# A change to a kernel

A Trainium2 kernel in Tile for eight cores. Each change is traced through the code before it is run; then its result is given, and at the end why.

## The inputs

From the reference program:

~~~python
D_MODEL = 1024
BATCH = 1
SEQ = 256
DEPTH = 2
CHUNK = 64
N_PREV_CHUNKS = 8
BAND = (N_PREV_CHUNKS + 1) * CHUNK
BAND_PAD = N_PREV_CHUNKS * CHUNK
D_CONV = D_MODEL // 2
D_ATT = D_MODEL - D_CONV
D_MIX = D_CONV + D_ATT
HEAD_DIM = 64
N_HEADS = D_ATT // HEAD_DIM
CONV_WIDTH = 31
MAX_REL = 128
N_REL = 2 * MAX_REL + 1
D_IN_COLS = 2 * D_CONV + 3 * D_ATT
D_FF_DENSE = 2816
N_EXPERTS = 8
TOP_K = 2
D_FF_EXPERT = 3584
N_DENSE = (DEPTH + 1) // 2
N_MOE = DEPTH // 2
EPS = 1e-6
NEG_INF = -1e30
kernel_name = "hybrid_conformer_chunkattn_moe_adaln"
_drawn_inputs = setup_float32
def setup_float32(seed: int = 0) -> dict:
    key = jax.random.key(0)
    ks = jax.random.split(key, 24)
    f32 = jnp.float32
    def nrm(k, shape, scale):
        return jax.random.normal(k, shape, f32) * scale
    return {
        "x": nrm(ks[0], (BATCH, SEQ, D_MODEL), 1.0),
        "c": nrm(ks[1], (BATCH, D_MODEL), 1.0),
        "w_ada": nrm(ks[2], (DEPTH, D_MODEL, 6 * D_MODEL), 0.5 * D_MODEL ** -0.5),
        "b_ada": nrm(ks[3], (DEPTH, 6 * D_MODEL), 0.02),
        "norm_mix_g": 1.0 + nrm(ks[4], (DEPTH, D_MODEL), 0.02),
        "norm_ffn_g": 1.0 + nrm(ks[5], (DEPTH, D_MODEL), 0.02),
        "w_in": nrm(ks[6], (DEPTH, D_MODEL, D_IN_COLS), D_MODEL ** -0.5),
        "w_out": nrm(ks[7], (DEPTH, D_MIX, D_MODEL), D_MIX ** -0.5),
        "conv_w": nrm(ks[8], (DEPTH, CONV_WIDTH, 1, D_CONV), CONV_WIDTH ** -0.5),
        "conv_b": nrm(ks[9], (DEPTH, D_CONV), 0.02),
        "conv_ln_g": 1.0 + nrm(ks[10], (DEPTH, D_CONV), 0.02),
        "conv_ln_b": nrm(ks[11], (DEPTH, D_CONV), 0.02),
        "q_norm_g": 1.0 + nrm(ks[12], (DEPTH, HEAD_DIM), 0.02),
        "k_norm_g": 1.0 + nrm(ks[13], (DEPTH, HEAD_DIM), 0.02),
        "rel_bias": nrm(ks[14], (DEPTH, N_HEADS, N_REL), 0.5),
        "ffn_w_gate": nrm(ks[15], (N_DENSE, D_MODEL, D_FF_DENSE), D_MODEL ** -0.5),
        "ffn_w_up": nrm(ks[16], (N_DENSE, D_MODEL, D_FF_DENSE), D_MODEL ** -0.5),
        "ffn_w_down": nrm(ks[17], (N_DENSE, D_FF_DENSE, D_MODEL), D_FF_DENSE ** -0.5),
        "moe_w_router": nrm(ks[18], (N_MOE, D_MODEL, N_EXPERTS), D_MODEL ** -0.5),
        "moe_b_router": nrm(ks[19], (N_MOE, N_EXPERTS), 0.01),
        "moe_w_gate": nrm(ks[20], (N_MOE, N_EXPERTS, D_MODEL, D_FF_EXPERT), D_MODEL ** -0.5),
        "moe_w_up": nrm(ks[21], (N_MOE, N_EXPERTS, D_MODEL, D_FF_EXPERT), D_MODEL ** -0.5),
        "moe_w_down": nrm(ks[22], (N_MOE, N_EXPERTS, D_FF_EXPERT, D_MODEL), D_FF_EXPERT ** -0.5),
    }
def setup_float32(seed=0):
    import zlib
    import numpy as np
    out = dict(_drawn_inputs(seed))
    spreads = {}
    factors = {'norm_mix_g': 8.0,
     'norm_ffn_g': 2.881,
     'conv_b': 4.939,
     'conv_ln_g': 5.16,
     'conv_ln_b': 8.0,
     'q_norm_g': 8.0,
     'k_norm_g': 8.0,
     'moe_b_router': 3.891}
    for name, (base, spread) in spreads.items():
        noise = np.random.default_rng([zlib.crc32(name.encode()), seed]).standard_normal(out[name].shape)
        drawn = base * np.exp(spread * noise) if base else spread * noise
        out[name] = __import__('jax').numpy.asarray(drawn.astype(out[name].dtype))
    for name, factor in factors.items():
        out[name] = (out[name] * factor).astype(out[name].dtype)
    return out
def setup_inputs():
    return {k: jnp.asarray(v).astype(jnp.bfloat16) for k, v in setup_float32(0).items()}
~~~

## The kernel

This version passes the check below. Parts that the changes do not touch are left out, as marked.

~~~python
from concourse import mybir
import concourse.bass as bass
BF = mybir.dt.bfloat16
FH = mybir.dt.float16
F32 = mybir.dt.float32
ACTF = mybir.ActivationFunctionType
ALU = mybir.AluOpType
AX = mybir.AxisListType
CORES = ("core_a", "core_b", "hbm")
G = [list(range(8))]
EPS = 1e-6
C = 112
FB = 512
NB = 7
NA = 3
def input_shard_spec():
    return {
        "c": (None, CORES),
        "w_ada": (None, CORES, None),
        "conv_w": (None, None, None, CORES),
        "conv_b": (None, CORES),
        "conv_ln_g": (None, CORES),
        "conv_ln_b": (None, CORES),
        "rel_bias": (None, CORES, None),
        "ffn_w_gate": (None, None, CORES),
        "ffn_w_up": (None, None, CORES),
        "ffn_w_down": (None, CORES, None),
        "moe_w_gate": (None, CORES, None, None),
        "moe_w_up": (None, CORES, None, None),
        "moe_w_down": (None, CORES, None, None),
    }
def kernel(tc, ins, outs):
    nc = tc.nc
    V, A, T, P, SP = nc.vector, nc.scalar, nc.tensor, nc.gpsimd, nc.sync
    from contextlib import ExitStack
    with ExitStack() as es:
        pool = es.enter_context(tc.sbuf_pool(name="main", bufs=1))
        moe = es.enter_context(tc.sbuf_pool(name="moe", bufs=1))
        pp = es.enter_context(tc.psum_pool(name="ps", bufs=1))
        dpool = es.enter_context(tc.tile_pool(name="dr", bufs=1, space=bass.MemoryType.DRAM))
        early_cm = tc.sbuf_pool(name="early", bufs=1)
        early = early_cm.__enter__()
        def mk(p, shape, dt, name, **kw):
            return p.tile(shape, dt, name=name, **kw)
        def mm(n=512):
            return pp.tile([128, n], F32, name="mm", tag="mm", bufs=4)
        def sm(shape, dt=F32):
            return pp.tile(shape, dt, name="sm", tag="sm", bufs=2)
        es.enter_context(tc.manual_schedule(engines={mybir.EngineType.PE, mybir.EngineType.DVE, mybir.EngineType.Activation}))
        c_t = mk(pool, [128, 1], BF, "c_t")
        A.dma_start(out=c_t[:], in_=ins["c"].rearrange("o p -> p o"))
        A.preload_act_table_set("natural_log_exp_and_others")
        adat = [mk(moe, sh, BF, f"ada{i}", tag=tg, bufs=NA) for i, (sh, tg) in enumerate((([128, 8, FB], "moe_w_gate"), ([128, 8, FB], "moe_w_up"), ([128, 4, 1024], "wd")))]
        adaf = [t[:].rearrange("p a b -> p (a b)") for t in adat]
        def ada(l, j):
            i = l * 6 + j
            return adaf[i // 4][:, (i % 4) * 1024:(i % 4) * 1024 + 1024]
        wq = []
        def wdma(out, in_, depth=3):
            d = SP.dma_start(out=out, in_=in_)
            if len(wq) >= depth:
                tc.add_manual_dep(d.ins, wq[-depth], mybir.DependencyInfo(mybir.DependencyClass.Sync, mybir.DependencyReason.DATA), reason="pace")
            wq.append(d.ins.name)
            return d
        SP.dma_start(out=adaf[0][:, 0:2048], in_=ins["w_ada"][0, :, 0:2048])
        x_sb = mk(early, [128, 2, 1024], BF, "x_sb", tag="xs4", bufs=1)
# ... lines 67 to 70 left out
        A.dma_start(out=gn[:, 0], in_=ins["norm_mix_g"].rearrange("l (p k) -> p l k", k=8))
        A.dma_start(out=b_ada[:, 0], in_=ins["b_ada"][0].rearrange("(j p k) -> p j k", j=6, k=8))
        ident = mk(pool, [128, 128], BF, "ident")
        V.memset(ident[:], 1.0)
        P.affine_select(out=ident[:], in_=ident[:], pattern=[[-1, 128]], compare_op=ALU.is_equal, fill=0.0, base=0, channel_multiplier=1)
# ... lines 76 to 84 left out
        V.tensor_copy(idf[:], ident[:])
        idh = mk(pool, [128, 128], FH, "idh")
        V.tensor_copy(idh[:], ident[:])
        id2 = mk(pool, [128, 64], BF, "id2")
        V.tensor_tensor(out=id2[:], in0=ident[:, 0:64], in1=ident[:, 64:128], op=ALU.add)
# ... lines 90 to 98 left out
        for t, v in ((flip, 1.0), (ustr, 1.0), (onesd, 1.0 / 1024), (ones1, 1.0), (ones8, 1.0 / 512)):
            V.memset(t[:], v)
        zz = [mk(pool, [128, 288], FH, f"zz{l}") for l in range(2)]
        for l in range(2):
            V.memset(zz[l][:], 0.0)
# ... lines 104 to 107 left out
        def load_win(l):
            v = ins["w_in"][l].rearrange("(p k) (j c) -> p k j c", k=8, j=5)
            for k in range(8):
                wdma(win[l][:, k], v[:, k, :, bass.ds(pid * 64, 64)], 4)
        def load_wo(l):
            v = ins["w_out"][l].rearrange("(h c) d -> h c d", h=2)
            for h in range(2):
                SP.dma_start(out=wo[l][h * 64:h * 64 + 64, :], in_=v[h, bass.ds(pid * 64, 64), :])
        ext = mk(dpool, [2, 384], BF, "ext")
        bias = [mk(pool, [128, 2, 256], BF, f"bias{l}") for l in range(2)]
        def read_bias(l):
            for m in range(2):
                n = 128 * (m + 1)
                o = l * 384 + 128 - 128 * m
                base = ext[:, :]
                ap = bass.AP(tensor=base.tensor, offset=base.offset + o, ap=[[1, 128], [1, n]])
                SP.dma_start(out=bias[l][:, m, 0:n], in_=ap)
        load_win(0)
        cbv = mk(pool, [64, 3, 2], BF, "cbv")
        qkg = mk(pool, [64, 2, 2], BF, "qkg")
        for i, nm in enumerate(("conv_b", "conv_ln_g", "conv_ln_b")):
            SP.dma_start(out=cbv[:, i], in_=ins[nm].rearrange("l p -> p l"))
        SP.dma_start(out=qkg[:, 0], in_=ins["q_norm_g"].rearrange("l p -> p l"))
# ... lines 131 to 144 left out
        FT = [(0, 128), (128, 128), (256, 96)]
        for i, (o, n) in enumerate(FT):
            wdma(fd[0:n, i, :], ins["ffn_w_down"][0, o:o + n, :])
        load_win(1)
# ... lines 149 to 151 left out
        SP.dma_start(out=wr[:], in_=ins["moe_w_router"][0].rearrange("(p k) e -> p k e", k=8))
        SP.dma_start(out=br[:], in_=ins["moe_b_router"][0:1, :].broadcast_to([32, 8]))
        def load_moe(p, b, wg, wu, wd, nbuf, depth=3):
            for lst, nm in ((wg, "moe_w_gate"), (wu, "moe_w_up")):
                t = mk(p, [128, 8, FB], BF, f"{nm}{b}", tag=nm, bufs=nbuf)
                v = ins[nm][0, 0].rearrange("(p k) f -> p k f", k=8)
                for k in range(0, 8, 2):
                    wi = wdma(t[:, k:k + 2, :], v[:, k:k + 2, b * FB:b * FB + FB], depth)
                    if b == NA and k == 0 and nm == "moe_w_gate":
                        tc.add_manual_dep(wi.ins, cmi.ins.name, mybir.DependencyInfo(mybir.DependencyClass.Sync, mybir.DependencyReason.DATA), reason="after")
# ... lines 162 to 170 left out
        def rsqrt(out, in_, scale=1.0):
            n = out.shape[0]
            A.activation(out=out, in_=in_, func=ACTF.Ln, scale=scale, bias=epst[0:n, :])
            A.activation(out=out, in_=out, func=ACTF.Exp, scale=-0.5)
        def sig(tmp, g, scale=1.0, bias=None):
            n = tmp.shape[0]
            A.activation(out=tmp, in_=g, func=ACTF.Relu, bias=c80[0:n, :] if bias is None else bias, scale=scale)
            A.activation(out=tmp, in_=tmp, func=ACTF.Exp, scale=-1.0, bias=c80[0:n, :])
            A.activation(out=tmp, in_=tmp, func=ACTF.Ln, bias=1.0)
            A.activation(out=tmp, in_=tmp, func=ACTF.Exp, scale=-1.0)
        def gate(out, g, mul, tmp):
            sig(tmp, g)
            V.tensor_tensor(out=out, in0=mul, in1=tmp, op=ALU.mult)
        def spin(n):
            junk = pp.tile([128, 512], F32, name="junk", tag="acc1", bufs=1)[:].rearrange("p (a b) -> p a b", a=4)
            for i in range(n):
                T.matmul(junk, lhsT=ident[:], rhs=ident[:].unsqueeze(1).broadcast_to([128, 4, 128]), start=(i == 0), stop=(i == n - 1))
        cth = mk(pool, [128, 1], F32, "cth")
        cf = mk(pool, [128, 1], F32, "cf")
# ... lines 190 to 192 left out
        V.tensor_tensor(out=cact[:, 1:2], in0=cf[:], in1=cact[:, 0:1], op=ALU.subtract)
        modv = mk(pool, [128, 2, 6, 8], F32, "modv")
        def ada_mm(cols):
            ps = sm([128, len(cols) * 8, 2])
            for i, (l, j) in enumerate(cols):
                w = ada(l, j).rearrange("p (q k) -> p k q", k=8)
                for k in range(8):
                    T.matmul(ps[:, i * 8 + k, :], lhsT=w[:, k, :], rhs=cact[:], start=True, stop=True)
            return ps
        def ada_send(ps, n, tag):
            src = mk(pool, [128, n * 8], F32, f"msrc{tag}")
            V.tensor_reduce(out=src[:], in_=ps[:], axis=AX.X, op=ALU.add)
            dst = mk(pool, [128, 8, n * 8], F32, f"mdst{tag}")
            with tc.collective(replica_groups=G, shared_outs=[dst[:]], sems=1, stream=f"m{tag}") as cc:
                inc = cc.remote_dma_broadcast_einops(dst[:], src[:], remote_sem=cc.sems[0], repeat="R p f -> S p R f")
                cc.wait_inc(cc.sems[0], inc, acquire=[dst[:]])
            return dst
        def mod_sum(dst, l, j0, nj, off):
            s = modv[:, l, j0:j0 + nj, :].rearrange("p j k -> p (j k)")
            V.tensor_reduce(out=s, in_=dst[:, :, off:off + nj * 8].rearrange("p r f -> p f r"), axis=AX.X, op=ALU.add)
            V.tensor_tensor(out=s, in0=s, in1=b_ada[:, l, j0:j0 + nj, :].rearrange("p j k -> p (j k)"), op=ALU.add)
        Ag = mk(pool, [128, 2, 2, 8], F32, "Ag")
        def mk_A(w, l):
            V.scalar_tensor_tensor(out=Ag[:, w, l, :], in0=modv[:, l, 1 + 3 * w, :], scalar=1.0, in1=gn[:, w, l, :], op0=ALU.add, op1=ALU.mult)
# ... lines 217 to 222 left out
        def prep_w2(l):
            return P.tensor_tensor(out=W2[:, l * 16:l * 16 + 16], in0=id2[:].unsqueeze(1).broadcast_to([128, 16, 64]), in1=w2c[:, l * 16:l * 16 + 16].unsqueeze(2).broadcast_to([128, 16, 64]), op=ALU.mult)
        def mask_bias(l):
            V.memset(bias[l][64:128, 0, 64:128], -1e30)
            V.memset(bias[l][64:128, 1, 192:256], -1e30)
        P.affine_select(out=flip[:], in_=flip[:], pattern=[[1, 128]], compare_op=ALU.is_equal, fill=0.0, base=-127, channel_multiplier=1)
        rst = mk(early, [128, 2], F32, "rst")
        sqj = mk(early, [128, 1024], BF, "sqj", tag="sqj", bufs=1)
        for m in range(2):
            A.activation(out=sqj[:], in_=x_sb[:, m, :], func=ACTF.Square, accum_out=rst[:, m:m + 1])
        rsqrt(rst[:], rst[:], 1.0 / 1024)
        xT = mk(early, [128, 8, 256], BF, "xT")
        def xtr(m):
            ps = pp.tile([128, 8, 128], BF, name="mm", tag="mm", bufs=4)
            for k in range(8):
                T.transpose(ps[:, k, :], x_sb[:, m, :].rearrange("p (q k) -> p k q", k=8)[:, k, :], ident[:])
            V.tensor_copy(xT[:, :, m * 128:m * 128 + 128], ps[:])
        xtr(0)
        xtr(1)
        ps = ada_mm([(0, 0), (0, 1)])
# ... lines 243 to 247 left out
        ps = sm([128, 32], BF)
# ... lines 249 to 251 left out
        A.activation(out=rx[:], in_=prx[:], func=ACTF.Copy)
        xn = mk(early, [128, 8, 256], F32, "xn")
        V.tensor_tensor(out=xn[:, 0:6], in0=xT[:, 0:6], in1=prx[:].unsqueeze(1).broadcast_to([128, 6, 256]), op=ALU.mult)
# ... lines 255 to 260 left out
        tc.add_manual_dep(w20.ins, xnp.ins.name, mybir.DependencyInfo(mybir.DependencyClass.NoSync, mybir.DependencyReason.DATA), reason="order")
# ... lines 262 to 276 left out
        def early_small():
            V.tensor_copy(cbf[:], cbv[:])
            V.tensor_scalar(out=c80b[:], in0=cbf[:, 2, :], scalar1=80.0, scalar2=None, op0=ALU.add)
            V.scalar_tensor_tensor(out=gqk[:], in0=qkg[:, 0], scalar=0.125, in1=qkg[:, 1], op0=ALU.mult, op1=ALU.mult)
            own_x()
            P.dma_start(out=gn[:, 1], in_=ins["norm_ffn_g"].rearrange("l (p k) -> p l k", k=8))
            P.dma_start(out=b_ada[:, 1], in_=ins["b_ada"][1].rearrange("(j p k) -> p j k", j=6, k=8))
            w21 = prep_w2(1)
            tc.add_manual_dep(w21.ins, hlp.ins.name, mybir.DependencyInfo(mybir.DependencyClass.NoSync, mybir.DependencyReason.DATA), reason="order")
            P.iota(iot[:], pattern=[[1, C]], base=0, channel_multiplier=0, allow_small_or_imprecise_dtypes=True)
            P.affine_select(out=ustr[:], in_=ustr[:], pattern=[[1, 128]], compare_op=ALU.is_gt, fill=0.0, base=0, channel_multiplier=-1)
        xown = mk(pool, [128, 8, 32], F32, "xown")
        def own_x():
            ps = sm([128, 8, 32], BF)
            for k in range(8):
                T.transpose(ps[:, k, :], xo_sb[:].rearrange("p (q k) -> p k q", k=8)[:, k, :], ident[0:32, 0:32])
            V.tensor_copy(xown[:], ps[:])
        def send_half(src, name, hh):
            dst = mk(pool, [128, 8, 128], FH, f"rcv_{name}{hh}", tag=f"rcv{hh}", bufs=1)
            with tc.collective(replica_groups=G, shared_outs=[dst[:]], sems=1, stream=f"a2a{name}{hh}") as cc:
                inc = cc.remote_dma_broadcast_einops(dst[:], src[:].rearrange("p s k t -> p s (k t)"), remote_sem=cc.sems[0], rearrange="R p S f -> S p R f")
                cc.wait_inc(cc.sems[0], inc, acquire=[dst[:]])
            return dst
        def sum_half(dst):
            ps = mm()
            for r in range(8):
                T.matmul(ps[:, 0:128], lhsT=idh[:], rhs=dst[:, r, :], start=(r == 0), stop=(r == 7))
            return ps
        def snd_tiles(name):
            return [mk(pool, [128, 8, 4, 32], FH, f"snd_{name}{hh}", tag=f"snd{hh}", bufs=1) for hh in range(2)]
        def snd_copy(snd, ps, k, gvec):
            o = snd[k // 4][:, :, k % 4, :]
            src = ps.rearrange("p (s t) -> p s t", s=8)
            if k % 2 == 1:
                V.tensor_scalar(out=o, in0=src, scalar1=gvec[:, k:k + 1], scalar2=None, op0=ALU.mult)
            else:
                A.activation(out=o, in_=src, func=ACTF.Copy, scale=gvec[:, k:k + 1])
        def send_partials(lhs, rhs_list, name, gvec, after=None):
            snd = snd_tiles(name)
            nl = len(rhs_list) - 1
            pss = [mm() for _ in range(4)]
            if nl:
                for k in range(8):
                    for i in range(nl):
                        T.matmul(pss[k // 2][:, k % 2 * 256:k % 2 * 256 + 256], lhsT=lhs(i, k), rhs=rhs_list[i], start=(i == 0 and k % 2 == 0), stop=False, skip_group_check=True)
            dsts = []
            for kk in range(0, 8, 2):
                for k in (kk, kk + 1):
                    ps = pss[k // 2][:, k % 2 * 256:k % 2 * 256 + 256]
                    if nl:
                        T.matmul(ps, lhsT=lhs(nl, k), rhs=rhs_list[nl], start=False, stop=True, skip_group_check=True)
                    else:
                        T.matmul(ps, lhsT=lhs(0, k), rhs=rhs_list[0], start=(k == kk), stop=True, skip_group_check=True)
                for k in (kk, kk + 1):
                    snd_copy(snd, pss[k // 2][:, k % 2 * 256:k % 2 * 256 + 256], k, gvec)
                if kk % 4 == 2:
                    dsts.append(send_half(snd[kk // 4], name, kk // 4))
            if after is not None:
                after()
            return [sum_half(d) for d in dsts]
        def resid(pss):
            for hh, ps in enumerate(pss):
                V.tensor_tensor(out=xown[:, hh * 4:hh * 4 + 4], in0=xown[:, hh * 4:hh * 4 + 4], in1=ps[:, 0:128].rearrange("p (k t) -> p k t", k=4), op=ALU.add)
        def own_h(w, l, hb=None):
            sq = mk(pool, [128, 8, 32], BF, "osq", tag="osq", bufs=2)
            for hh in range(2):
                A.activation(out=sq[:, hh * 4:hh * 4 + 4], in_=xown[:, hh * 4:hh * 4 + 4], func=ACTF.Square)
            spin(2)
            ps = sm([128, 32])
            for k in range(8):
                T.matmul(ps[:], lhsT=onesd[:], rhs=sq[:, k, :], start=(k == 0), stop=(k == 7))
            t1 = mk(pool, [128, 8, 32], F32, "ot1", tag="ot1", bufs=2)
            V.tensor_tensor(out=t1[:], in0=xown[:], in1=Ag[:, w, l, :].unsqueeze(2).broadcast_to([128, 8, 32]), op=ALU.mult)
            r = mk(pool, [128, 32], F32, "or", tag="or", bufs=2)
            rsqrt(r[:], ps[:])
            V.tensor_tensor(out=t1[:], in0=t1[:], in1=r[:].unsqueeze(1).broadcast_to([128, 8, 32]), op=ALU.mult)
            if hb is not None:
                V.tensor_tensor(out=hb, in0=t1[:], in1=modv[:, l, 3 * w, :].unsqueeze(2).broadcast_to([128, 8, 32]), op=ALU.add)
                return
            h = mk(pool, [128, 8, 32], F32, "oh", tag="oh", bufs=1)
            V.tensor_tensor(out=h[:], in0=t1[:], in1=modv[:, l, 3 * w, :].unsqueeze(2).broadcast_to([128, 8, 32]), op=ALU.add)
            return h
        def ag_h(w, l):
            hb = mk(pool, [128, 32, 8], FH, "hb", tag="hb", bufs=2)
            own_h(w, l, hb[:].rearrange("p t k -> p k t"))
            spin(13)
            dst = mk(early, [128, 256, 8], FH, f"hall{w}{l}", tag="hall", bufs=1)
            with tc.collective(replica_groups=G, shared_outs=[dst[:]], sems=1, stream=f"ag{w}{l}") as cc:
                inc = cc.remote_dma_broadcast_einops(dst[:].rearrange("p (r t) k -> p r (t k)", r=8), hb[:].rearrange("p t k -> p (t k)"), remote_sem=cc.sems[0], repeat="R p f -> S p R f")
                cc.wait_inc(cc.sems[0], inc, acquire=[dst[:]])
            return dst
        def mix(l, hr, hl, lo=None):
            ag = mm()
            for k in range(8):
                T.matmul(ag[:, 0:256], lhsT=win[l][:, k, 0:2, :].rearrange("p j c -> p (j c)"), rhs=hr(k), start=(k == 0), stop=(k == 7))
            qkv = [mm(), mm()]
            for m in range(2):
                for k in range(8):
                    T.matmul(qkv[m][:, 0:192], lhsT=hl(k, m), rhs=win[l][:, k, 2:5, :].rearrange("p j c -> p (j c)"), start=(k == 0), stop=(k == 7 and lo is None))
            tg = mk(early, [64, 256], F32, "tg", tag="tg", bufs=1)
            sig(tg[:], ag[64:128, 0:256])
# ... lines 378 to 381 left out
            qn = mk(early, [128, 2, 2, 64], F32, "qn", tag="qn", bufs=1)
            vs = mk(early, [128, 2, 64], FH, "vs", tag="vs", bufs=1)
            def qknorm():
                for m in range(2):
                    A.activation(out=sq[:, m].rearrange("p a b -> p (a b)"), in_=qkv[m][:, 0:128], func=ACTF.Square)
                V.tensor_reduce(out=ss[:], in_=sq[:].rearrange("p m a b -> p (m a) b"), axis=AX.X, op=ALU.add)
                rsqrt(ss[:], ss[:], 1.0 / 64)
                for m in range(2):
                    V.tensor_tensor(out=qn[:, m], in0=qkv[m][:, 0:128].rearrange("p (a b) -> p a b", a=2), in1=ss[:, 2 * m:2 * m + 2].unsqueeze(2).broadcast_to([128, 2, 64]), op=ALU.mult)
            if lo is None:
                qknorm()
            else:
                early_small()
            def lopass(m):
                for k in range(8):
                    T.matmul(qkv[m][:, 0:192], lhsT=lo(k, m), rhs=win[l][:, k, 2:5, :].rearrange("p j c -> p (j c)"), start=False, stop=(k == 7))
            pc = sm([64, 256])
            for j in range(16):
                T.matmul(pc[:], lhsT=W2[:, l * 16 + j, :], rhs=zz[l][:, 2 * j:2 * j + 256], start=(j == 0), stop=(j == 15))
            zc = mk(early, [64, 256], F32, "zc", tag="zc", bufs=1)
            zs = mk(early, [64, 2, 256], BF, "zs", tag="zs", bufs=1)
            V.tensor_scalar(out=zs[:, 0], in0=pc[:], scalar1=cbf[:, 0, l:l + 1], scalar2=None, op0=ALU.add)
            A.activation(out=zs[:, 1], in_=pc[:], func=ACTF.Square, bias=cbf[:, 0, l:l + 1])
            A.activation(out=zc[:], in_=pc[:], func=ACTF.Identity, bias=cbf[:, 0, l:l + 1])
            if lo is None:
                spin(2)
            else:
                lopass(0)
            pst = sm([1, 512])
            T.matmul(pst[:], lhsT=ones1[:], rhs=zs[:].rearrange("p a b -> p (a b)"), start=True, stop=True)
            if lo is not None:
                lopass(1)
            st = mk(early, [1, 512], F32, "st", tag="st", bufs=1)
            V.tensor_copy(st[:, 0:256], pst[:, 0:256])
            A.activation(out=st[:, 256:512], in_=pst[:, 256:512], func=ACTF.Copy)
            sta = mk(early, [8, 512], F32, "sta", tag="sta", bufs=1)
            with tc.collective(replica_groups=G, shared_outs=[sta[:]], sems=1, stream=f"st{l}") as cc:
                inc = cc.remote_dma_broadcast_einops(sta[:], st[:], remote_sem=cc.sems[0], repeat="R p f -> S (R p) f")
                cc.wait_inc(cc.sems[0], inc, acquire=[sta[:]])
            if lo is not None:
                pa = ada_mm([(0, j) for j in range(2, 6)])
                qknorm()
                d1 = ada_send(pa, 4, "b")
            for m in range(2):
                A.activation(out=vs[:, m], in_=qkv[m][:, 128:192], func=ACTF.Copy)
            pt = sm([128, 256])
            for m in range(2):
                T.transpose(pt[:, m * 128:m * 128 + 128], qn[:, m].rearrange("p a b -> p (a b)"), idf[:])
            qT = mk(early, [64, 256], F32, "qT", tag="qT", bufs=1)
            kT = mk(early, [64, 256], F32, "kT", tag="kT", bufs=1)
            V.tensor_scalar(out=qT[:], in0=pt[0:64, :], scalar1=gqk[:, l:l + 1], scalar2=None, op0=ALU.mult)
            A.activation(out=kT[:], in_=pt[64:128, :], func=ACTF.Copy)
            if l == 0:
                mask_bias(0)
            me = mk(early, [64, 256], F32, "me", tag="qsq", bufs=1)
            va = mk(early, [64, 256], F32, "va", tag="va", bufs=1)
            def ln_head():
                psum = mm()
                T.matmul(psum[0:64, :], lhsT=ones8[:], rhs=sta[:], start=True, stop=True)
                A.activation(out=me[:], in_=psum[0:64, 0:256], func=ACTF.Square)
                V.tensor_tensor(out=zc[:], in0=zc[:], in1=psum[0:64, 0:256], op=ALU.subtract)
                V.tensor_tensor(out=va[:], in0=psum[0:64, 256:512], in1=me[:], op=ALU.subtract)
                V.tensor_scalar(out=va[:], in0=va[:], scalar1=0.0, scalar2=None, op0=ALU.max)
                rsqrt(va[:], va[:])
            if lo is not None:
                ln_head()
            Pm = []
            for m in range(2):
                n = 128 * (m + 1)
                ps = mm()
                T.matmul(ps[:, 0:n], lhsT=flip[:], rhs=bias[l][:, m, 0:n], start=True, stop=False)
                T.matmul(ps[:, 0:n], lhsT=qT[:, m * 128:m * 128 + 128], rhs=kT[:, 0:n], start=False, stop=True)
                mx = mk(early, [128, 1], F32, "mx", tag="mx", bufs=2)
                V.tensor_reduce(out=mx[:], in_=ps[:, 0:n], axis=AX.X, op=ALU.max, negate=True)
                pe = mk(early, [128, 256], F32, "pe", tag="pe", bufs=2)
                sme = mk(early, [128, 1], F32, "sme", tag="sme", bufs=2)
                A.activation(out=pe[:, 0:n], in_=ps[:, 0:n], func=ACTF.Exp, bias=mx[:], accum_out=sme[:])
                Pm.append((pe, sme, n))
                if m == 0 and lo is None:
                    ln_head()
            yT = mk(early, [128, 256], FH, "yT", tag="yT", bufs=1)
            th = mk(early, [64, 256], F32, "th", tag="tg", bufs=1)
            def ln_mid():
                V.tensor_tensor(out=zc[:], in0=zc[:], in1=va[:], op=ALU.mult)
                sig(th[:], zc[:], cbf[:, 1, l:l + 1], c80b[:, l:l + 1])
                V.tensor_scalar(out=va[:], in0=zc[:], scalar1=cbf[:, 1, l:l + 1], scalar2=cbf[:, 2, l:l + 1], op0=ALU.mult, op1=ALU.add)
            ln_mid()
            Pb = []
            for pe, sme, n in Pm:
                ri = mk(early, [128, 1], F32, "ri", tag="ri", bufs=2)
                V.reciprocal(ri[:], sme[:])
                pb = mk(early, [128, 256], FH, "pb", tag="pb", bufs=2)
                V.tensor_scalar(out=pb[:, 0:n], in0=pe[:, 0:n], scalar1=ri[:], scalar2=None, op0=ALU.mult)
                Pb.append(pb)
            ppt = sm([128, 3, 128], FH)
            T.transpose(ppt[:, 0], Pb[0][:, 0:128], idh[:])
            T.transpose(ppt[:, 1], Pb[1][:, 0:128], idh[:])
            T.transpose(ppt[:, 2], Pb[1][:, 128:256], idh[:])
            pT = mk(early, [128, 3, 128], FH, "pT", tag="pT", bufs=1)
            V.tensor_copy(pT[:], ppt[:])
            po = sm([64, 256])
            T.matmul(po[:, 0:128], lhsT=vs[:, 0], rhs=pT[:, 0], start=True, stop=True)
            T.matmul(po[:, 128:256], lhsT=vs[:, 0], rhs=pT[:, 1], start=True, stop=False)
            T.matmul(po[:, 128:256], lhsT=vs[:, 1], rhs=pT[:, 2], start=False, stop=True)
            V.tensor_copy(yT[64:128, :], po[:])
            if l == 0:
                mod_sum(d1, 0, 2, 4, 0)
                mk_A(1, 0)
                spin(2)
            else:
                spin(6)
            V.tensor_tensor(out=yT[0:64, :], in0=va[:], in1=th[:], op=ALU.mult)
            wv = wo[l][:].rearrange("c (q k) -> c k q", k=8)
            def mods():
                if l == 0:
                    pa = ada_mm([(1, j) for j in range(6)])
                    mask_bias(1)
                    dc.append(ada_send(pa, 6, "c"))
                else:
                    spin(6)
            ps = send_partials(lambda i, k: wv[:, k, :], [yT[:]], f"mix{l}", modv[:, l, 2, :], mods)
            resid(ps)
        dc = []
        mix(0, lambda k: hT0[:, k, :], lambda k, m: hT0[:, k, m * 128:m * 128 + 128], lambda k, m: hL0[:, k, m * 128:m * 128 + 128])
        hall = ag_h(1, 0)
        pgs = [[mm() for _ in FT], [mm()] + [pp.tile([128, 512], F32, name=f"up{i}", tag=f"acc{i}", bufs=1) for i in range(2)]]
        ths = [mk(early, [128, 256], F32, f"fth{i}") for i in range(3)]
        hid = []
        for w, t in ((0, fg), (1, fu)):
            for i, (o, n) in enumerate(FT):
                for k in range(8):
                    T.matmul(pgs[w][i][0:n, 0:256], lhsT=t[:, k, o:o + n], rhs=hall[:, :, k], start=(k == 0), stop=(k == 7))
        for i, (o, n) in enumerate(FT):
            sig(ths[i][0:n, :], pgs[0][i][0:n, 0:256])
            V.tensor_tensor(out=ths[i][0:n, :], in0=pgs[0][i][0:n, 0:256], in1=ths[i][0:n, :], op=ALU.mult)
            hd = mk(early, [128, 256], FH, f"hid{i}")
            V.tensor_tensor(out=hd[0:n, :], in0=ths[i][0:n, :], in1=pgs[1][i][0:n, 0:256], op=ALU.mult)
            hid.append(hd[0:n, :])
        mod_sum(dc[0], 1, 0, 6, 0)
        mk_A(0, 1)
        mk_A(1, 1)
        fdv = fd[:].rearrange("p i (q k) -> p i k q", k=8)
        ps = send_partials(lambda i, k: fdv[0:FT[i][1], i, k, :], hid, "ffn0", modv[:, 0, 5, :], lambda: spin(14))
        resid(ps)
        hall1 = ag_h(0, 1)
        mix(1, lambda k: hall1[:, :, k], lambda k, m: hall1[:, m * 128:m * 128 + 128, k])
        wrf = mk(pool, [128, 8, 8], F32, "wrf")
        V.tensor_copy(wrf[:], wr[:])
        brf = mk(pool, [1, 8], F32, "brf")
        V.tensor_copy(brf[:], br[0:1, :])
        onef = mk(pool, [1, 32], F32, "onef")
        V.memset(onef[:], 1.0)
        h2 = own_h(1, 1)
        pl = sm([32, 8])
        hb2 = mk(pool, [128, 8, 32], FH, "hb2")
        A.activation(out=hb2[:], in_=h2[:], func=ACTF.Copy)
        T.matmul(pl[:], lhsT=onef[:], rhs=brf[:], start=True, stop=False)
        for k in range(8):
            T.matmul(pl[:], lhsT=h2[:, k, :], rhs=wrf[:, k, :], start=False, stop=(k == 7))
        ph = pp.tile([32, 1024], FH, name="mm", tag="mm", bufs=4)
        for k in range(8):
            T.transpose(ph[:, k * 128:k * 128 + 128], hb2[:, k, :], idh[:])
        lg = pl
        mx8 = mk(pool, [32, 8], F32, "mx8")
        V.max(out=mx8[:], in_=lg[:])
        nv1 = mk(pool, [32, 1], F32, "nv1")
        V.tensor_scalar(out=nv1[:], in0=mx8[:, 0:1], scalar1=-1.0, scalar2=None, op0=ALU.mult)
        ee = mk(pool, [32, 8], F32, "ee")
        A.activation(out=ee[:], in_=lg[:], func=ACTF.Exp, bias=nv1[:])
        hsnd = mk(pool, [32, 1024], FH, "hsnd")
        A.activation(out=hsnd[:, 0:512], in_=ph[:, 0:512], func=ACTF.Copy)
        V.tensor_copy(hsnd[:, 512:1024], ph[:, 512:1024])
        V.scalar_tensor_tensor(out=ee[:], in0=lg[:], scalar=mx8[:, 1:2], in1=ee[:], op0=ALU.is_ge, op1=ALU.mult)
        es_ = mk(pool, [32, 1], F32, "es_")
        V.tensor_reduce(out=es_[:], in_=ee[:], axis=AX.X, op=ALU.add)
        V.reciprocal(es_[:], es_[:])
        cmbf = mk(pool, [32, 8], F32, "cmbf")
        cmi = V.tensor_scalar(out=cmbf[:], in0=ee[:], scalar1=es_[:], scalar2=None, op0=ALU.mult)
        htok = mk(pool, [128, 2, 1024], FH, "htok")
        ctok = mk(pool, [128, 2, 8], F32, "ctok")
        for dst, src, nm in ((htok, hsnd, "h"), (ctok, cmbf, "c")):
            with tc.collective(replica_groups=G, shared_outs=[dst[:]], sems=1, stream=f"moeag{nm}") as cc:
                inc = cc.remote_dma_broadcast_einops(
                    dst[:], src[:], remote_sem=cc.sems[0], repeat="R (a b) c -> S (R a) b c", sizes={"a": 16, "b": 2})
                cc.wait_inc(cc.sems[0], inc, acquire=[dst[:]])
        spin(18)
        early_cm.__exit__(None, None, None)
        late = es.enter_context(tc.sbuf_pool(name="late", bufs=1, reuse_waits="tile"))
        wg, wu, wd = list(moe_w[0]), list(moe_w[1]), list(moe_w[2])
        for b in range(NA, NA + 3):
            load_moe(late, b, wg, wu, wd, 3, 4)
        for b in range(NA + 3, NB):
            load_moe(moe, b, wg, wu, wd, NA, 4)
        pidv = V.partition_id()
        cm = mk(pool, [128, 2], F32, "cm")
        sel = mk(pool, [128, 2], BF, "sel")
        V.tensor_scalar(out=sel[:], in0=ctok[:, :, bass.ds(pidv, 1)].rearrange("p f o -> p (f o)"), scalar1=0.0, scalar2=None, op0=ALU.is_gt)
        V.tensor_copy(cm[:], ctok[:, :, bass.ds(pidv, 1)].rearrange("p f o -> p (f o)"))
        pp_ = sm([128, 2])
        T.matmul(pp_[:, 0:1], lhsT=ustr[:], rhs=sel[:, 0:1], start=True, stop=False, skip_group_check=True)
        T.matmul(pp_[:, 0:1], lhsT=ustr[:], rhs=sel[:, 1:2], start=False, stop=False, skip_group_check=True)
        T.matmul(pp_[:, 1:2], lhsT=ustr[:], rhs=sel[:, 0:1], start=False, stop=False, skip_group_check=True)
        T.matmul(pp_[:, 1:2], lhsT=ustr[:], rhs=sel[:, 1:2], start=False, stop=False, skip_group_check=True)
        T.matmul(pp_[:, 1:2], lhsT=ident[:], rhs=sel[:, 0:1], start=False, stop=True, skip_group_check=True)
        pos = mk(pool, [128, 2], F32, "pos")
        V.tensor_copy(pos[:], pp_[:])
        self32 = mk(pool, [128, 2], F32, "self32")
        V.tensor_copy(self32[:], sel[:])
        onec = mk(pool, [128, 1], BF, "onec")
        P.memset(onec[:], 1.0)
        pcn = sm([1, 1])
        for f in range(2):
            T.matmul(pcn[:], lhsT=sel[:, f:f + 1], rhs=onec[:], start=(f == 0), stop=(f == 1))
        cnti = mk(pool, [1, 1], mybir.dt.int32, "cnti")
        snd = snd_tiles("moe")
        cnt = []
        def moe_pass(p):
            psh = pos
            if p:
                psh = mk(pool, [128, 2], F32, f"pos{p}")
                V.tensor_scalar(out=psh[:], in0=pos[:], scalar1=-float(p * C), scalar2=None, op0=ALU.add)
            PM = mk(pool, [128, 2, C], FH, f"PM{p}", tag="PM", bufs=1)
            PC = mk(pool, [128, 2, C], BF, f"PC{p}", tag="PC", bufs=1)
            for f in range(2):
                V.tensor_scalar(out=PM[:, f], in0=iot[:], scalar1=psh[:, f:f + 1], scalar2=self32[:, f:f + 1], op0=ALU.is_equal, op1=ALU.mult)
            hg = mk(pool, [128, 8, C], FH, f"hg{p}", tag="hg", bufs=1)
            for hh in range(2):
                ps = mm()
                for q in range(4):
                    k = hh * 4 + q
                    for f in range(2):
                        T.matmul(ps[:, q * C:q * C + C], lhsT=htok[:, f, k * 128:k * 128 + 128], rhs=PM[:, f], start=(f == 0), stop=(f == 1))
                o = hg[:, hh * 4:hh * 4 + 4, :].rearrange("p k c -> p (k c)")
                if hh == 0:
                    V.tensor_copy(o, ps[:, 0:4 * C])
                else:
                    A.activation(out=o, in_=ps[:, 0:4 * C], func=ACTF.Copy)
            for f in range(2):
                V.tensor_scalar(out=PC[:, f], in0=iot[:], scalar1=psh[:, f:f + 1], scalar2=cm[:, f:f + 1], op0=ALU.is_equal, op1=ALU.mult)
            if p == 0:
                V.tensor_copy(cnti[:], pcn[:])
            pcp = sm([C, 2, 128], BF)
            for f in range(2):
                T.transpose(pcp[:, f], PC[:, f], ident[:])
            PCT = mk(pool, [C, 128, 2], BF, f"PCT{p}", tag="PCT", bufs=1)
            V.tensor_copy(PCT[:].rearrange("c p f -> c f p"), pcp[:])
            acc = [pp.tile([128, 4, C], F32, name=f"acc{p}{i}", tag=f"acc{i}", bufs=1) for i in range(2)]
            hids = {}
            if p == 0:
                pwg, pwu, pwd = wg, wu, wd
            else:
                pwg, pwu, pwd = [], [], []
            def reload(b):
                for lst, nm in ((pwg, "moe_w_gate"), (pwu, "moe_w_up")):
                    t = mk(late, [128, 8, FB], BF, f"{nm}{b}r{p}", tag=nm, bufs=3)
                    v = ins[nm][0, 0].rearrange("(p k) f -> p k f", k=8)
                    SP.dma_start(out=t[:], in_=v[:, :, b * FB:b * FB + FB])
                    lst.append(t)
                t = mk(late, [128, 4, 1024], BF, f"wd{b}r{p}", tag="wd", bufs=3)
                SP.dma_start(out=t[:], in_=ins["moe_w_down"][0, 0, b * FB:b * FB + FB, :].rearrange("(i p) d -> p i d", p=128))
                pwd.append(t)
            def gu(b):
                pg, pu = mm(), mm()
                for w, ps in ((pwg[b], pg), (pwu[b], pu)):
                    for i in range(4):
                        for k in range(8):
                            T.matmul(ps[:, i * C:i * C + C], lhsT=w[:, k, i * 128:i * 128 + 128], rhs=hg[:, k, :], start=(k == 0), stop=(k == 7))
                tmp = mk(pool, [128, 4 * C], F32, "mtmp", tag="mtmp", bufs=2)
                sig(tmp[:], pg[:, 0:4 * C])
                hd = mk(pool, [128, 4, C], BF, "mhid", tag="mhid", bufs=2)
                V.tensor_tensor(out=tmp[:], in0=pg[:, 0:4 * C], in1=tmp[:], op=ALU.mult)
                V.tensor_tensor(out=hd[:].rearrange("p i c -> p (i c)"), in0=tmp[:], in1=pu[:, 0:4 * C], op=ALU.mult)
                hids[b] = hd
            def down(b):
                for i in range(4):
                    wv = pwd[b][:, i, :].rearrange("p (q k) -> p k q", k=8)
                    for k in range(8):
                        T.matmul(acc[k // 4][:, k % 4, :], lhsT=wv[:, k, :], rhs=hids[b][:, i, :], start=(b == 0 and i == 0 and k % 4 == 0), stop=False, skip_group_check=True)
            for b in range(NB):
                if p:
                    reload(b)
                gu(b)
                if b:
                    down(b - 1)
                if b == 3 and p == 0:
                    cnt.append(nc.values_load(cnti[0:1, 0:1], min_val=0, max_val=256, skip_runtime_bounds_check_because="a count of 256 zero-one flags"))
            yt = mk(pool, [128, 8, C], BF, f"yt{p}", tag="yt", bufs=1)
            ysd = mk(pool, [C, 8, 128], BF, f"ysd{p}", tag="ysd", bufs=1)
            wvl = [pwd[NB - 1][:, i, :].rearrange("p (q k) -> p k q", k=8) for i in range(4)]
            def last_down(hh):
                for k in range(hh * 4, hh * 4 + 4):
                    for i in range(4):
                        T.matmul(acc[hh][:, k % 4, :], lhsT=wvl[i][:, k, :], rhs=hids[NB - 1][:, i, :], start=False, stop=(i == 3), skip_group_check=True)
            def tail_yt(hh):
                for k in range(hh * 4, hh * 4 + 4):
                    eng = V.tensor_copy if k % 2 else A.copy
                    eng(yt[:, k], acc[hh][:, k % 4])
            def tail_tr(hh):
                py = sm([C, 4, 128], BF)
                for k in range(4):
                    T.transpose(py[:, k], yt[:, hh * 4 + k, :], ident[:])
                A.copy(ysd[:, hh * 4:hh * 4 + 2], py[:, 0:2])
                V.tensor_copy(ysd[:, hh * 4 + 2:hh * 4 + 4], py[:, 2:4])
            def tail_sc(hh):
                for kk in range(hh * 4, hh * 4 + 4, 2):
                    ps = mm()
                    for k in (kk, kk + 1):
                        T.matmul(ps[:, k % 2 * 256:k % 2 * 256 + 256], lhsT=ysd[:, k, :], rhs=PCT[:].rearrange("c p f -> c (p f)"), start=(k == kk), stop=True, skip_group_check=True)
                    for k in (kk, kk + 1):
                        src = ps[:, k % 2 * 256:k % 2 * 256 + 256]
                        if p == 0:
                            snd_copy(snd, src, k, modv[:, 1, 5, :])
                        else:
                            o = snd[k // 4][:, :, k % 4, :]
                            V.scalar_tensor_tensor(out=o, in0=src.rearrange("p (s t) -> p s t", s=8), scalar=modv[:, 1, 5, k:k + 1], in1=o, op0=ALU.mult, op1=ALU.add)
            last_down(0)
            last_down(1)
            tail_yt(0)
            tail_tr(0)
            tail_yt(1)
            tail_sc(0)
            tail_tr(1)
            tail_sc(1)
        moe_pass(0)
        with tc.If(cnt[0] > C):
            moe_pass(1)
            with tc.If(cnt[0] > 2 * C):
                moe_pass(2)
        dsts = [send_half(snd[hh], "moe", hh) for hh in range(2)]
        resid([sum_half(d) for d in dsts])
        xb = mk(pool, [128, 8, 32], BF, "xb")
        V.tensor_copy(xb[:], xown[:])
        po = sm([32, 8, 128], BF)
        for k in range(8):
            T.transpose(po[:, k], xb[:, k, :], ident[:])
        fin = mk(pool, [32, 128, 8], BF, "fin")
        fv = fin[:].rearrange("t p k -> t k p")
        V.tensor_copy(fv[:, 0:4], po[:, 0:4])
        A.copy(fv[:, 4:8], po[:, 4:8])
        fall = mk(pool, [128, 2, 1024], BF, "fall")
        with tc.collective(replica_groups=G, shared_outs=[fall[:]], sems=1, stream="fin") as cc:
            inc = cc.remote_dma_broadcast_einops(
# ... lines 724 to 727 left out
~~~

## The check

Each version is built for the chip and then run in the instruction-level simulator with its race detector on. The run must end, and the outputs must be finite and agree with the reference within bounds. A version can fail by a data race, a semaphore race, a deadlock, NaN or inf, wrong values, a read of memory that it has not written, or a refusal by the build. The simulator fills memory that was never written with NaN and refuses most reads of bytes that still belong to an earlier tile. Tile gives a tile its slot at its first write; tiles of one tag take their slots in the order in which the code first writes them, while other ready work may be reordered; a deadlock over slots is found when the kernel is built.

## Change 1, to the kernel above

~~~diff
--- before.py
+++ after.py
@@ -9,7 +9,7 @@
 CORES = ("core_a", "core_b", "hbm")
 G = [list(range(8))]
 EPS = 1e-6
-C = 112
+C = 128
 FB = 512
 NB = 7
 NA = 3
@@ -531,6 +531,8 @@
         V.tensor_copy(brf[:], br[0:1, :])
         onef = mk(pool, [1, 32], F32, "onef")
         V.memset(onef[:], 1.0)
+        t0s = mk(pool, [128, 1], F32, "t0s")
+        P.memset(t0s[:], 0.0)
         h2 = own_h(1, 1)
         pl = sm([32, 8])
         hb2 = mk(pool, [128, 8, 32], FH, "hb2")
@@ -564,6 +566,12 @@
                 inc = cc.remote_dma_broadcast_einops(
                     dst[:], src[:], remote_sem=cc.sems[0], repeat="R (a b) c -> S (R a) b c", sizes={"a": 16, "b": 2})
                 cc.wait_inc(cc.sems[0], inc, acquire=[dst[:]])
+        gub = [mm() for _ in range(4)]
+        for i, t in enumerate(gub):
+            if i % 2:
+                A.activation(out=t[:], in_=t0s[:].broadcast_to([128, 512]), func=ACTF.Copy)
+            else:
+                V.memset(t[:], 0.0)
         spin(18)
         early_cm.__exit__(None, None, None)
         late = es.enter_context(tc.sbuf_pool(name="late", bufs=1, reuse_waits="tile"))
@@ -592,9 +600,19 @@
         pcn = sm([1, 1])
         for f in range(2):
             T.matmul(pcn[:], lhsT=sel[:, f:f + 1], rhs=onec[:], start=(f == 0), stop=(f == 1))
-        cnti = mk(pool, [1, 1], mybir.dt.int32, "cnti")
+        cnti = mk(pool, [1, 2], mybir.dt.int32, "cnti")
+        V.tensor_copy(cnti[:, 0:1], pcn[:])
+        V.tensor_scalar(out=cnti[:, 1:2], in0=pcn[:], scalar1=16.0, scalar2=float(C), op0=ALU.max, op1=ALU.min)
         snd = snd_tiles("moe")
         cnt = []
+        shr = {}
+        def width():
+            r = nc.values_load(cnti[0:1, 1:2], engines=[mybir.EngineType.PE, mybir.EngineType.DVE, mybir.EngineType.Activation], min_val=16, max_val=C, skip_runtime_bounds_check_because="clamped before the load")
+            for eng in (T, A, V):
+                shr[eng] = eng.shape_register(0)
+                eng.move_shape([shr[eng]], [[(1, r)] if eng is T else [(C, 4), (1, r)]])
+        def dyn(p, eng, ap):
+            return ap if p else ap.shape_from_register(shr[eng])
         def moe_pass(p):
             psh = pos
             if p:
@@ -604,9 +622,9 @@
             PC = mk(pool, [128, 2, C], BF, f"PC{p}", tag="PC", bufs=1)
             for f in range(2):
                 V.tensor_scalar(out=PM[:, f], in0=iot[:], scalar1=psh[:, f:f + 1], scalar2=self32[:, f:f + 1], op0=ALU.is_equal, op1=ALU.mult)
-            hg = mk(pool, [128, 8, C], FH, f"hg{p}", tag="hg", bufs=1)
+            hg = mk(pool, [128, 8, C], BF, f"hg{p}", tag="hg", bufs=1)
             for hh in range(2):
-                ps = mm()
+                ps = sm([128, 512])
                 for q in range(4):
                     k = hh * 4 + q
                     for f in range(2):
@@ -618,8 +636,6 @@
                     A.activation(out=o, in_=ps[:, 0:4 * C], func=ACTF.Copy)
             for f in range(2):
                 V.tensor_scalar(out=PC[:, f], in0=iot[:], scalar1=psh[:, f:f + 1], scalar2=cm[:, f:f + 1], op0=ALU.is_equal, op1=ALU.mult)
-            if p == 0:
-                V.tensor_copy(cnti[:], pcn[:])
             pcp = sm([C, 2, 128], BF)
             for f in range(2):
                 T.transpose(pcp[:, f], PC[:, f], ident[:])
@@ -627,6 +643,8 @@
             V.tensor_copy(PCT[:].rearrange("c p f -> c f p"), pcp[:])
             acc = [pp.tile([128, 4, C], F32, name=f"acc{p}{i}", tag=f"acc{i}", bufs=1) for i in range(2)]
             hids = {}
+            if p == 0:
+                width()
             if p == 0:
                 pwg, pwu, pwd = wg, wu, wd
             else:
@@ -641,11 +659,11 @@
                 SP.dma_start(out=t[:], in_=ins["moe_w_down"][0, 0, b * FB:b * FB + FB, :].rearrange("(i p) d -> p i d", p=128))
                 pwd.append(t)
             def gu(b):
-                pg, pu = mm(), mm()
+                pg, pu = gub[b % 2 * 2], gub[b % 2 * 2 + 1]
                 for w, ps in ((pwg[b], pg), (pwu[b], pu)):
                     for i in range(4):
                         for k in range(8):
-                            T.matmul(ps[:, i * C:i * C + C], lhsT=w[:, k, i * 128:i * 128 + 128], rhs=hg[:, k, :], start=(k == 0), stop=(k == 7))
+                            T.matmul(dyn(p, T, ps[:, i * C:i * C + C]), lhsT=w[:, k, i * 128:i * 128 + 128], rhs=dyn(p, T, hg[:, k, :]), start=(k == 0), stop=(k == 7))
                 tmp = mk(pool, [128, 4 * C], F32, "mtmp", tag="mtmp", bufs=2)
                 sig(tmp[:], pg[:, 0:4 * C])
                 hd = mk(pool, [128, 4, C], BF, "mhid", tag="mhid", bufs=2)
@@ -656,7 +674,7 @@
                 for i in range(4):
                     wv = pwd[b][:, i, :].rearrange("p (q k) -> p k q", k=8)
                     for k in range(8):
-                        T.matmul(acc[k // 4][:, k % 4, :], lhsT=wv[:, k, :], rhs=hids[b][:, i, :], start=(b == 0 and i == 0 and k % 4 == 0), stop=False, skip_group_check=True)
+                        T.matmul(dyn(p, T, acc[k // 4][:, k % 4, :]), lhsT=wv[:, k, :], rhs=dyn(p, T, hids[b][:, i, :]), start=(b == 0 and i == 0 and k % 4 == 0), stop=False, skip_group_check=True)
             for b in range(NB):
                 if p:
                     reload(b)
@@ -666,16 +684,18 @@
                 if b == 3 and p == 0:
                     cnt.append(nc.values_load(cnti[0:1, 0:1], min_val=0, max_val=256, skip_runtime_bounds_check_because="a count of 256 zero-one flags"))
             yt = mk(pool, [128, 8, C], BF, f"yt{p}", tag="yt", bufs=1)
+            P.memset(yt[:], 0.0)
             ysd = mk(pool, [C, 8, 128], BF, f"ysd{p}", tag="ysd", bufs=1)
             wvl = [pwd[NB - 1][:, i, :].rearrange("p (q k) -> p k q", k=8) for i in range(4)]
             def last_down(hh):
                 for k in range(hh * 4, hh * 4 + 4):
                     for i in range(4):
-                        T.matmul(acc[hh][:, k % 4, :], lhsT=wvl[i][:, k, :], rhs=hids[NB - 1][:, i, :], start=False, stop=(i == 3), skip_group_check=True)
+                        T.matmul(dyn(p, T, acc[hh][:, k % 4, :]), lhsT=wvl[i][:, k, :], rhs=dyn(p, T, hids[NB - 1][:, i, :]), start=False, stop=(i == 3), skip_group_check=True)
             def tail_yt(hh):
-                for k in range(hh * 4, hh * 4 + 4):
-                    eng = V.tensor_copy if k % 2 else A.copy
-                    eng(yt[:, k], acc[hh][:, k % 4])
+                if hh == 0:
+                    V.tensor_copy(dyn(p, V, yt[:, 0:4]), dyn(p, V, acc[0][:]))
+                else:
+                    A.activation(out=dyn(p, A, yt[:, 4:8]), in_=dyn(p, A, acc[1][:]), func=ACTF.Copy)
             def tail_tr(hh):
                 py = sm([C, 4, 128], BF)
                 for k in range(4):
~~~

### Trace

1. The diff, hunk by hunk.
   - `C` goes from 112 to 128. This alters `iot`, `PM`, `PC`, `hg`, `PCT`, `acc`, `mtmp`, `mhid`, `yt`, `ysd` and the thresholds `cnt[0] > C` and `> 2 * C`.
   - `t0s` `[128, 1]` F32 is added, zeroed on GpSimd.
   - `gub` is four `mm()` tiles, filled with zeros by ScalarE and VectorE before `spin(18)`.
   - `cnti` grows to `[1, 2]` and is written before `moe_pass`. `shr`, `width` and `dyn` are added.
   - `hg` becomes BF, and its PSUM source becomes `sm([128, 512])`. The late `cnti` copy is removed.
   - `width()` is called in pass 0.
   - `gu` takes `pg, pu` from `gub`, with register widths on the matmuls of pass 0.
   - `down` and `last_down` take register widths.
   - `yt` is zeroed by GpSimd, and `tail_yt` becomes one copy per half.

2. `C = 128`, shapes. `acc` is `[128, 4, 128]` F32, 512 values or 2048 bytes, exactly one bank. `ps[:, 0:4 * C]` covers 512 columns, the whole bank. `pcp` is `[128, 2, 128]` and `ysd` is `[128, 8, 128]`; both have 128 partitions. `yt[:, hh * 4 + k, :]` transposes 128 by 128 against the 128-wide `ident`. With at most 256 tokens, pass 0 covers 0..127 and pass 1 covers 128..255, so the pass 2 branch is built but is never taken. SBUF grows by 16 columns in a few tiles, which is small, and the total cannot be formed from the printed lines. Shapes close.

3. PSUM budget by tag. `mm` has 4 banks, `sm` 2, `acc0` 1 and `acc1` 1, which is 8 of 8. `sm([128, 512])` in F32 is 2 KiB and fits its slot. The budget is full, so any holder of an `mm` slot must give it up before a fifth `mm` tile can be written.

4. `t0s` and the zero fill. `P.memset(t0s[:], 0.0)` writes SBUF, which GpSimd may do. `A.activation(out=t[:], in_=t0s[:].broadcast_to([128, 512]), func=ACTF.Copy)` writes F32 to PSUM, a 4-byte dtype. `V.memset(t[:], 0.0)` is legal for the same reason. Even indices 0 and 2 go to VectorE, odd 1 and 3 to ScalarE. Each tile is its own bank. Earlier `mm` users such as `ph` are read out into `hsnd` before this point, so four slots can be obtained. After this point `gub[0..3]` hold all four `mm` slots.

5. `cnti`. `V.tensor_copy(cnti[:, 0:1], pcn[:])` and the clamp to 16..128 write both columns from one PSUM input each. `values_load(cnti[0:1, 1:2], ...)` and the later load of `cnti[0:1, 0:1]` read those names after the writes. The removed copy has its replacement. This closes.

6. Unwritten columns at a narrow width, say r = 70. `T.matmul(dyn(p, T, ps[:, i * C:i * C + C]), ...)` writes columns 0..69 of each block of 128. `sig(tmp[:], pg[:, 0:4 * C])` and the two multiplies read all 512 columns. Columns 70..127 hold the zeros of step 4, so `hd` is finite there. `down` reads only 70 columns of `hids`, and `tail_yt` reads 70 of each `acc` block, with `yt` zeroed beforehand. The register pattern `[(C, 4), (1, r)]` matches both `yt[:, 0:4]` and `acc`, whose block step is 128. No NaN by this path.

7. The accumulation flags. `start=(b == 0 and i == 0 and k % 4 == 0)` clears the bits of the whole bank on the quadrants written, as the Trainium skill's PSUM page states, and later narrow writes to the other blocks find their bits clear and overwrite. In `gu`, each of the four blocks has its own `start` on k = 0 and completes its eight matmuls before the next block begins, so a clear loses no open sum. This closes.

8. `hg` as BF beside BF weights and BF `hids`. Operand dtypes agree, and the rounding change is slight. `PM` and `htok` stay FH together. This closes.

9. Who holds the `mm` slots, and until when? `gu` for every pass reads `pg, pu = gub[b % 2 * 2], gub[b % 2 * 2 + 1]`. There is no test of `p`. First trip, pass 0: b = 0 uses `gub[0]`, `gub[1]`; b = 1 uses `gub[2]`, `gub[3]`; b = 3 uses 2 and 3; last, b = 6, uses 0 and 1. That part merely reuses live tiles and asks for no slot.

10. Next in pass 0 comes `tail_sc(0)`, with `ps = mm()` for kk = 0 and kk = 2, then `tail_sc(1)` with kk = 4 and 6. Each asks for a new tile of tag `mm`, `bufs=4`. Its first write is the matmul with `ysd` and `PCT`, and that write needs a free slot. All four slots belong to `gub[0..3]`. Is any of them finished by then? After pass 0 the code has `with tc.If(cnt[0] > C): moe_pass(1)`, whose `gu(0)` writes and reads `gub[0]`, `gub[1]` again and whose `gu(1)` uses `gub[2]`, `gub[3]`. `moe_pass(2)` does so once more. A tile is released only after all its accessors, and these accessors are traced whether or not the branch runs.

11. Follow the cycle. `tail_sc(0)` of pass 0 needs a slot of `gub`. `gub[0]` is released only after its accesses in passes 1 and 2. Those sit after `tail_sc(0)` in the code, inside a block that is scheduled as a unit, and PE, VectorE and ScalarE are in `manual_schedule`, so their instructions keep written order. The pass 1 matmuls cannot come before the pass 0 tail. The tile waits for a release that waits for the tile's own successors. No other tag can serve the request. The old code had `pg, pu = mm(), mm()`, where each pair ended within its own trip, so no `mm` tile lived across the tail. Nothing in the printed lines frees `gub` early.

12. Remaining places, briefly. `hg` now uses two `sm` tiles, and `pcp` then needs a third, which takes the slot of `pos`-type tiles already read out; `sm` tiles all end in program order, so that tag has no such cycle. `P.memset(yt[:], 0.0)` precedes the copies into `yt`, and the tile dependencies order them. Whether the shape-register calls are accepted with three engines is not shown; the Trainium skill does not say.

13. Weighing. The widths, zeros and flags close. The slot cycle of steps 9 to 11 is certain on every schedule: four `mm` slots are held by tiles with uses in later passes, while pass 0's tail requests four more. It does not depend on token counts, since both conditional passes are built. The forecast is a deadlock over `mm` slots found at the build; a refusal of some shape-register operand is the lesser possibility.

Verdict before the run: it deadlocks (chance of passing: 6 in 100).

### Result

The version deadlocked.

~~~text
concourse.bass_interp.DeadlockException: Deadlock detected!
Tile mm_2195 (needed by I-2196, InstMatmult from kernel.py::709) is waiting for a slot of tag 'mm' (without tag= or offset=, a tile's tag is its name) of pool 'ps' (bufs=4); all of that tag's slots are held by mm_1275, mm_1276, mm_1277, mm_1278.
If the tiles on a line above must be live at the same time, raise bufs= for their tag or give some of them another tag.
Core 0, ins I-2197, InstMatmult from kernel.py::709 deadlocked waiting for instruction I-2196, InstMatmult from kernel.py::709 to start in instruction I-2197
Core 0, ins I-2198, InstActivation from kernel.py::313 deadlocked waiting for instruction I-2196, InstMatmult from kernel.py::709 to complete in instruction I-2198
Core 0, ins I-2198, InstActivation from kernel.py::313 deadlocked waiting for instruction I-2197, InstMatmult from kernel.py::709 to complete in instruction I-2198
Core 0, ins I-2199, InstTensorScalarPtr from kernel.py::311 deadlocked waiting for instruction I-2196, InstMatmult from kernel.py::709 to complete in instruction I-2199
Core 0, ins I-2199, InstTensorScalarPtr from kernel.py::311 deadlocked waiting for instruction I-2198, InstActivation from kernel.py::313 to complete in instruction I-2199
Core 0, ins I-2199, InstTensorScalarPtr from kernel.py::311 deadlocked waiting for instruction I-2197, InstMatmult from kernel.py::709 to complete in instruction I-2199
Core 0, ins I-2201, InstMatmult from kernel.py::709 deadlocked waiting for instruction I-2197, InstMatmult from kernel.py::709 to start in instruction I-2201
Core 0, ins I-2202, InstMatmult from kernel.py::709 deadlocked waiting for instr
~~~

## Trying a fix

Steps 9 to 11 found this: mm_1275 to mm_1278 are the four `gub` tiles, and mm_2195 is the tail tile of the `ysd` matmul at 709. Passes 1 and 2 must take fresh `mm` tiles, so that pass 0 alone uses `gub`.

~~~diff
--- before.py
+++ after.py
@@ -660,5 +660,5 @@
                 pwd.append(t)
             def gu(b):
-                pg, pu = gub[b % 2 * 2], gub[b % 2 * 2 + 1]
+                pg, pu = (mm(), mm()) if p else (gub[b % 2 * 2], gub[b % 2 * 2 + 1])
                 for w, ps in ((pwg[b], pg), (pwu[b], pu)):
                     for i in range(4):
~~~

The last accesses of `gub` are now in trips 5 and 6 of pass 0, before `tail_sc(0)`, so all four slots come free. Later passes write full widths, need no zero fill, and take two short-lived tiles per trip as the kernel did before the change. PSUM stays at eight banks and SBUF is unchanged. The remaining risk is a fault in the register-shaped accesses or in the BF `hg` rounding, hidden until now. A pass is likelier. Chance of passing: 77 in 100.

The patched version passed the check.

The run confirms that the slot cycle is gone and that no second fault shows in the check; the patched version was not run on a chip. The patch cures the fault for the check and keeps widths and zero fill in pass 0. The try's "must take fresh `mm` tiles" is too strong: giving `tail_sc` its tiles with `sm([128, 512])` is another place to mend, which no run tested.

## Why change 1 failed

The deciding rule is Tile's: a slot comes free only after its tile's last accessor, and accessors inside a `tc.If` are traced whether or not the branch is taken. Manual scheduling keeps PE, DVE and Activation in written order, so the later passes could not go ahead of pass 0's tail. Before the change, `pg, pu = mm(), mm()` gave each trip its own pair, and none outlived its pass.

On a chip. The build stops while the instructions are being ordered, so no program exists and nothing reaches a chip.

The trace in hindsight. The forecast was right. Steps 9 to 11 decided it, and the message bears them out.

Step 12 is false in "takes the slot of `pos`-type tiles": `pos` is an SBUF tile of `pool`. The `sm` order is `pp_`, `pcn`, two `hg` staging tiles, `pcp`; with `bufs=2`, `pcp` takes the slot of the first staging tile.

The doubt about the shape-register calls, held in steps 12 and 13, is settled for the build and simulator: the patched version leaves them as they were. The width of the `iot` tile and the SBUF total, touched in steps 1 and 2, rest on left-out lines; the passing run settles them for the build and simulator.

To carry over. When tiles are allocated once outside a function that is called several times, find their last use over all calls, conditional ones included. Then check whether an earlier call asks for a new tile of the same tag while `bufs` is already full.
